# A change to a kernel

A Trainium2 kernel in raw Bass for eight cores. Each change is traced through the code before it is run; then its result is given, and at the end why.

## The inputs

From the reference program:

~~~python
D_MODEL = 1024
BATCH = 8
SEQ = 2048
DEPTH = 1
DEC_BATCH = 128
DEC_SEQ = 1
PAST_LEN = 16384
MIX = D_MODEL
POOL_WIDTH = MIX // 2
POOL_WINDOWS = (2, 4, 8, 16)
POOL_GROUPS = len(POOL_WINDOWS)
POOL_GROUP_W = POOL_WIDTH // POOL_GROUPS
POOL_HIST = max(POOL_WINDOWS) - 1
CONV_CH = MIX - POOL_WIDTH
CONV_K = 31
CONV_HIST = CONV_K - 1
IN_COLS = POOL_WIDTH + 2 * CONV_CH
N_MEM = 256
MEM_HEADS = 4
MEM_HEAD_DIM = D_MODEL // MEM_HEADS
D_FF = -(-8 * D_MODEL // (3 * 256)) * 256
EPS = 1e-6
def setup_inputs(seed: int = 0) -> dict:
    key = jax.random.key(seed)
    ks = jax.random.split(key, 32)
    f32 = jnp.float32
    def nrm(k, shape, scale=1.0):
        return jax.random.normal(k, shape, f32) * scale
    def gain(k, shape):
        return 1.0 + 0.05 * jax.random.normal(k, shape, f32)
    return {
        "x_prompt": nrm(ks[0], (BATCH, SEQ, D_MODEL)),
        "x_sample": nrm(ks[1], (DEC_BATCH, DEC_SEQ, D_MODEL)),
        "mem_prompt": nrm(ks[2], (BATCH, N_MEM, D_MODEL)),
        "state_pool": nrm(ks[3], (DEPTH, DEC_BATCH, POOL_HIST, POOL_WIDTH)),
        "state_conv": nrm(ks[4], (DEPTH, DEC_BATCH, CONV_HIST, CONV_CH), 0.5),
        "cache_mem_k": nrm(ks[5], (DEPTH, DEC_BATCH, N_MEM, MEM_HEADS, MEM_HEAD_DIM)),
        "cache_mem_v": nrm(ks[6], (DEPTH, DEC_BATCH, N_MEM, MEM_HEADS, MEM_HEAD_DIM)),
        "g_mix": gain(ks[7], (DEPTH, D_MODEL)),
        "w_in": nrm(ks[8], (DEPTH, D_MODEL, IN_COLS), D_MODEL ** -0.5),
        "pool_map_w": nrm(ks[9], (DEPTH, POOL_GROUPS, POOL_GROUP_W, POOL_GROUP_W), POOL_GROUP_W ** -0.5),
        "pool_map_b": nrm(ks[10], (DEPTH, POOL_WIDTH), 0.02),
        "pool_scale": gain(ks[11], (DEPTH, POOL_WIDTH)),
        "conv_dw_w": nrm(ks[12], (DEPTH, CONV_K, CONV_CH), CONV_K ** -0.5),
        "conv_dw_b": nrm(ks[13], (DEPTH, CONV_CH), 0.02),
        "conv_ln_g": gain(ks[14], (DEPTH, CONV_CH)),
        "conv_ln_b": nrm(ks[15], (DEPTH, CONV_CH), 0.02),
        "w_out": nrm(ks[16], (DEPTH, MIX, D_MODEL), MIX ** -0.5),
        "g_attn": gain(ks[17], (DEPTH, D_MODEL)),
        "g_mem": gain(ks[18], (DEPTH, D_MODEL)),
        "w_q": nrm(ks[19], (DEPTH, D_MODEL, D_MODEL), D_MODEL ** -0.5),
        "w_k": nrm(ks[20], (DEPTH, D_MODEL, D_MODEL), D_MODEL ** -0.5),
        "w_v": nrm(ks[21], (DEPTH, D_MODEL, D_MODEL), D_MODEL ** -0.5),
        "w_o": nrm(ks[22], (DEPTH, D_MODEL, D_MODEL), D_MODEL ** -0.5),
        "g_ffn": gain(ks[23], (DEPTH, D_MODEL)),
        "w_gate": nrm(ks[24], (DEPTH, D_MODEL, D_FF), D_MODEL ** -0.5),
        "w_up": nrm(ks[25], (DEPTH, D_MODEL, D_FF), D_MODEL ** -0.5),
        "w_down": nrm(ks[26], (DEPTH, D_FF, D_MODEL), D_FF ** -0.5),
        "g_final": gain(ks[27], (D_MODEL,)),
    }
~~~

## The kernel

This version passes the check below. Parts that the changes do not touch are left out, as marked.

~~~python
from contextlib import ExitStack
import numpy as np
import concourse.bass as bass
import concourse.mybir as mybir
from concourse.bass_utils import run_bass_kernel_spmd
F32 = mybir.dt.float32
BF16 = mybir.dt.bfloat16
AF = mybir.ActivationFunctionType
ALU = mybir.AluOpType
AX = mybir.AxisListType
D = 1024
SEQ = 2048
NS = 16
NMEM = 256
DFF = 2816
EPS = 1e-6
POOL_W = (2, 4, 8, 16)
CONV_K = 31
NCORES = 8
NT = NS + SEQ
TILES = ((0, 264), (264, 264), (528, 512), (1040, 512), (1552, 512))
QT = ((0, 1), (2,), (3,), (4,))
Q_OF = (0, 0, 1, 2, 3)
PROMPT = ((16, 248, 0), (0, 264, 248), (0, 512, 0), (0, 512, 0), (0, 512, 0))
ATT = (528, 1040, 1552, 16)
NU = 16
FFN_TILES = (2, 3, 4, 1, 0)
BLOCKS = ((0, 6), (6, 6), (12, 5), (17, 5))
NBK = len(BLOCKS)
C_GMIX, C_GATT, C_GFFN, C_GMEM, C_GFIN = 0, 8, 16, 24, 32
C_PB, C_PS, C_CB, C_LG, C_LB = 40, 44, 48, 52, 56
C_EPS, C_L16 = 60, 61
C_MASK = 64
C_IC = 96
C_WS = 160
C_CW = 288
C_CS = 416
NCON = 420
CONV_ORDER = np.arange(128).reshape(32, 4).T.ravel()
STAGE = {e: s for s, es in {
    "sample_sums": ("win_sp", "win_s", "ect", "ect_sum", "cy_s"),
    "softmax_stats": ("mx", "nb", "rc", "mx_s", "nb_s", "rc_s"),
    "norm_rstd": ("lnv", "rstd", "tln", "trs", "s_ln", "s_rstd"),
    "ln_steps": ("ln_mean", "ln_msq", "ln_var", "ln_sub"),
# ... lines 45 to 50 left out
class Signals:
    def __init__(self, nc, es):
        self.nc, self.es = nc, es
        self.sem, self.count, self.value, self.counting = {}, {}, {}, True
    def build(self):
        self.count, self.counting = {}, False
    def up(self, name, *key, by=1):
        stage = STAGE.get(name, name)
        if stage not in self.sem:
            self.sem[stage] = self.es.enter_context(self.nc.semaphore(stage))
        self.count[stage] = self.count.get(stage, 0) + by
        self.value[(name,) + key] = self.sem[stage], self.count[stage]
        return self.sem[stage], by
    def dma(self, name, *key):
        return self.up(name, *key, by=16)
    def at(self, *key):
        return (None, 1) if self.counting else self.value[key]
    def last(self, name):
        return self.sem[name], self.count[name]
class Counting:
    def __getattr__(self, name):
        return lambda *a, **k: self
class Banks:
    def __init__(self):
        self.next, self.freed_by, self.of = 0, {}, {}
    def take(self, freed_by, skip=(), tag=None):
        while self.next in skip:
            self.next = (self.next + 1) % 8
        b = self.next
        self.next = (b + 1) % 8
        old = self.freed_by.get(b)
        self.freed_by[b] = freed_by
        self.of[tag or freed_by] = b
        return b, old
def hcol(t):
    return 16 if t == 4 else TILES[t][0]
def norm_cols(key):
    if key[0] == "mem":
        return 0, NMEM
    if key[0] == "n2":
        return ATT[key[1]], 512
    return TILES[key[1]]
NORMS = ([("n1", 0), ("n1", 1), ("n1", 2), ("n1", 3), ("mem", 0), ("n1", 4)] + [("n2", a) for a in range(4)]
         + [("n3", t) for t in FFN_TILES] + [("n4", t) for t in FFN_TILES])
NORM_BEFORE = {k: NORMS[i - 1] for i, k in enumerate(NORMS) if i}
FFN_STEPS = [(bk, t, j) for bk in range(NBK) for t in FFN_TILES for j in range(BLOCKS[bk][1])]
TILE_STEPS = [(bk, t) for bk in range(NBK) for t in FFN_TILES]
GATES = [(0, 0), (0, 1), (1, 0), (1, 1), (0, 2), (1, 2), (0, 3), (1, 3)] + [(t, j) for t in (2, 3, 4) for j in range(4)]
WIN_AT = (0, 0, 1, 1)
def adder(key):
    if key in (("n1", 0), ("n1", 1)):
        return "sums"
    return "addg" if key == ("mem", 0) or key == ("n3", 2) or key[0] == "n2" and key[1] else "addv"
def late(t):
    return t <= 2
def acc_of(key):
    return 1 if key == ("n4", 0) else 2 if key[0] == "mem" else 0
def acc_before(key):
    before = [k for k in NORMS[:NORMS.index(key)] if acc_of(k) == acc_of(key) and adder(k) != "sums"]
    return before[-1] if before else None
def p_slot(n):
    return n % 2 if n < 4 else (2, 0, 1)[(n - 4) % 3]
P_BEFORE = {n: max([i for i in range(n) if p_slot(i) == p_slot(n)], default=None) for n in range(NU)}
def build_program():
    nc = bass.Bass("TRN2", target_bir_lowering=False)
    def din(name, shape):
        return nc.dram_tensor(name, list(shape), F32, kind="ExternalInput").ap()
    def dout(name, shape):
        return nc.dram_tensor(name, list(shape), F32, kind="ExternalOutput").ap()
    x_d = din("x", [128, 8, NT])
    mem_d = din("mem", [128, 8, NMEM])
    sp_d = din("sp", [128, 4, 15, NS])
    sc_d = din("sc", [128, 4, 30, NS])
    ck_d = din("ck", [NS, 128, 8, NMEM])
    cv_d = din("cv", [NS, 128, 2, D])
    w_in_d = din("w_in", [128, 12, 8, 128])
    wmap_d = din("wmap", [128, 4, 128])
    w_out_d = din("w_out", [128, 8, 8, 128])
    w_q_d = din("w_q", [128, 8, D])
    w_qt_d = din("w_qt", [128, 8, D])
    w_k_d = din("w_k", [128, 8, 8, 128])
    w_v_d = din("w_v", [128, 8, D])
    w_o_d = din("w_o", [128, 8, D])
    w_f_d = din("w_ffn", [22, 128, 3 * D])
    con_d = din("consts", [128, NCON])
    id_d = din("ident", [128, 128])
    y_d = dout("y", [128, 8, NT])
    pp_d = dout("pool_p", [128, 4, 15])
    ps_d = dout("pool_s", [128, 4, 15, NS])
    cp_d = dout("conv_p", [128, 4, 30])
    cs_d = dout("conv_s", [128, 4, 30, NS])
    ko_d = dout("k_out", [128, 8, NMEM])
    vo_d = dout("v_out", [128, 8, NMEM])
    with ExitStack() as es:
        arena = es.enter_context(nc.sbuf_tensor("arena", [128, 212736 // 2], BF16))[:]
        ps_t = es.enter_context(nc.psum_tensor("ps", [128, 8, 512], F32))
        signals = Signals(nc, es)
        def buf(off, nbytes, dtype=BF16, pattern=None, **kw):
            a = arena[:, off // 2:(off + nbytes) // 2]
            if dtype != BF16:
                a = a.bitcast(dtype)
            return a.rearrange(pattern, **kw) if pattern else a
        X = buf(0, 66048, F32, "p (k t) -> p k t", k=8)
        H = buf(66048, 33024, BF16, "p (k t) -> p k t", k=8)
        con = buf(99072, 1680, F32)
        pbs = buf(102800, 16, F32)
        cyp = buf(102816, 256, F32, "p (c b) -> p c b", c=4)
        idb = buf(100752, 256)
        ones = buf(101008, 256)
        onesf = buf(101264, 512, F32)
        wmap = buf(101776, 1024, BF16, "p (g d) -> p g d", g=4)
        F = 103168
        w_in = buf(F, 24576, BF16, "p (j k n) -> p j k n", j=12, k=8)
        w_out = buf(F + 24576, 16384, BF16, "p (d k n) -> p d k n", d=8, k=8)
        R = buf(F + 40960, 17280, BF16, "p (d q c x) -> p d q c x", d=2, q=4, c=2)
        G = buf(F + 58240, 4352, BF16, "p (c x) -> p c x", c=4)
        a = buf(F + 62592, 8432, F32, "p (c x) -> p c x", c=4)
        pt = buf(F + 71024, 4216, F32, "p (i x) -> p i x", i=2)
        sg = buf(F + 75240, 4096, F32, "p (i x) -> p i x", i=2)
        diag = buf(F + 79336, 8192, BF16, "p (g k j) -> p g k j", g=16, k=8)
        cy = buf(F + 87528, 8448, F32, "p (c x) -> p c x", c=4)
        cm = buf(F + 95976, 4224, F32, "p (i x) -> p i x", i=2)
        gl = buf(F + 100200, 512, F32, "p (c x) -> p c x", c=4)
        ss = buf(F + 100712, 640, F32, "p (k b) -> p k b", k=10)
        sqc = H[:, 0:4, 1552:2064]
        mnt = H[:, 4:8, 1552:2064].rearrange("p i (j m) -> p i j m", j=2)
        sc = X[:, 0:4, 1552:2048].rearrange("p c (t b) -> p c t b", b=NS)
        sp = X[:, 4:8, 1552:1808].rearrange("p c (t b) -> p c t b", b=NS)
        r2 = X[:, 4:6, 1808:2064]
        mem = buf(F + 32768, 8192, F32, "p (k m) -> p k m", k=8)
        ect = buf(F + 95976, 1984, F32, "p (t b) -> p t b", b=NS)
        wst = buf(F + 95976 + 2048, 2048, F32, "p (c t b) -> p c t b", c=4, b=NS)
        cys = buf(F + 101416, 256, F32, "p (c b) -> p c b", c=4)
        sq = buf(F + 102400, 4096, F32, "p (i x) -> p i x", i=2)
        acc0 = buf(F + 106496, 2048, F32)
        sm_ = buf(F + 108544, 1024, F32)
        w_k = buf(F, 16384, BF16, "p (j k n) -> p j k n", j=8, k=8)
        w_q = buf(F, 16384, BF16, "p (k n) -> p k n", k=8)
        w_o = buf(F, 16384, BF16, "p (k n) -> p k n", k=8)
        KT = buf(F + 16384, 4096, BF16, "p (k m) -> p k m", k=8)
        VT = KT
        kst = buf(F + 20480, 4096, F32, "p (i m) -> p i m", i=4)
        qz = buf(F + 20480, 4096, BF16, "p (k x) -> p k x", k=8)
        ring = buf(F + 24576, 12288, BF16, "p (i x) -> p i x", i=3)
        vst = buf(F + 36864, 4096, F32, "p (i m) -> p i m", i=4)
        pz = buf(F + 36864, 4096, BF16, "p (k x) -> p k x", k=8)
        w_qt = buf(F + 40960, 16384, BF16, "p (k n) -> p k n", k=8)
        N = buf(F + 40960, 16384, BF16, "p (k n) -> p k n", k=8)
        M = buf(F + 57344, 16384, BF16, "p (k n) -> p k n", k=8)
        w_v = buf(F + 73728, 16384, BF16, "p (k n) -> p k n", k=8)
        pT = buf(F + 90112, 8192, BF16, "p (k x) -> p k x", k=8)
        pr = [buf(F + o, 2048) for o in (98304, 100352, 86016)]
        stat = sm_[:, 0:48].rearrange("p (i w h) -> p i w h", i=3, w=4)
        rs16 = sm_[:, 48:64]
        st_s = sm_[:, 64:68]
        p_s = buf(F + 69632, 512)
        o_s = buf(F + 70144, 512)
        oT = buf(F + 70656, 512, BF16, "p (c x) -> p c x", c=2)
        WSLOT = ((73728, 79872, 57344, 63488, 40960, 47104), (90112, 24576, 30720, 0, 6144, 12288))
        wg = [[buf(F + o, 2048, BF16, "p (k n) -> p k n", k=8) for o in s] for s in WSLOT]
        wu = [[buf(F + o + 2048, 2048, BF16, "p (k n) -> p k n", k=8) for o in s] for s in WSLOT]
        wd = [[buf(F + o + 4096, 2048) for o in s] for s in WSLOT]
        wj = [[buf(F + o, 6144) for o in s] for s in WSLOT]
        fsg = buf(F + 86016, 4096, F32, "p (i x) -> p i x", i=2)
        inter = [buf(F + o, 6144, BF16, "p (j x) -> p j x", j=6) for o in (18432, 96256)]
        acc1 = buf(F + 53248, 2048, F32)
        acc = (acc0, acc1, sm_)
        late_scale = (pt[:, 0, 0:264], pt[:, 1, 0:264], r2)
        epsc = con[:, C_EPS:C_EPS + 1]
        def col(c, n=1):
            return con[:, c:c + n]
        def bank(i):
            return ps_t[:, i, :]
        def bank16(i):
            return ps_t[:, i, :].bitcast(BF16).rearrange("p (f t) -> p f t", f=8)
        def small(i):
            return ps_t[:, i, 0:128].rearrange("p (k b) -> p k b", k=8)
        def unit_cols(n):
            c0 = ATT[n // 4] + 128 * (n % 4)
            return slice(c0, c0 + 128)
        def j_loads():
            return [(bk, j) for bk, (j0, nj) in enumerate(BLOCKS) for j in range(nj)]
        banks_of = {}
        def B_(*key):
            return banks_of["of"][key]
        def tensor_program(e, S):
# ... lines 237 to 239 left out
            def bank_for(*freed_by, tag=None):
                b, old = banks.take(freed_by, skip, tag)
                if old:
                    e.wait_ge(*S.at(*old))
                return b
            def group(out, pairs):
                n = len(pairs)
                for i, (l, r) in enumerate(pairs):
                    ins = e.matmul(out=out, lhsT=l, rhs=r, start=(i == 0), stop=(i == n - 1))
                return ins
            def norm_sum(key):
                n = norm_cols(key)[1]
                b = bank_for("lnv", *key)
                if adder(key) == "sums":
                    for k in range(8):
                        e.wait_ge(*S.at("sq", *key, k))
                        e.matmul(out=bank(b)[:, 0:n], lhsT=onesf, rhs=sq[:, k % 2, 0:n], start=(k == 0), stop=(k == 7)).then_inc(
                            *S.up("sums", *key, k))
                    return
                e.wait_ge(*S.at(adder(key), *key, 7))
                e.matmul(out=bank(b)[:, 0:n], lhsT=onesf, rhs=acc[acc_of(key)][:, 0:n], start=True, stop=True).then_inc(
                    *S.up("sum", *key))
            def token_sums(at):
                key = ("n2", at)
                b = bank_for("tln", at)
                e.wait_ge(*S.at(adder(key), *key, 7))
                for u in range(4):
                    i = e.matmul(out=bank(b)[:, u:u + 1], lhsT=acc0[:, 128 * u:128 * u + 128], rhs=onesf[:, 0:1], start=True,
                                 stop=True)
                i.then_inc(*S.up("tsum", at))
            def w_in_pair(t, j):
                n, h0 = TILES[t][1], hcol(t)
                rhs = [H[:, k, h0:h0 + n] for k in range(8)]
                if t == 0:
                    e.wait_ge(*S.at("w_in%d" % j))
                b = bank_for("glu", t, j)
                for k in range(8):
                    if j == 0:
                        e.wait_ge(*S.at("h", "n1", t, k))
                    i = e.matmul(out=bank(b)[:, 0:n], lhsT=w_in[:, 2 * j, k, :], rhs=rhs[k], start=(k == 0), stop=(k == 7))
                i.then_inc(*S.up("v_ps", t, j))
                b = bank_for("gr" if late(t) else "sig", t, j)
                group(bank(b)[:, 0:n], [(w_in[:, 2 * j + 1, k, :], rhs[k]) for k in range(8)]).then_inc(*S.up("g_ps", t, j))
            def w_in_a(t):
                n, h0 = TILES[t][1], hcol(t)
                for j in range(4):
                    if t == 0 and j % 2 == 0:
                        e.wait_ge(*S.at("w_in%d" % (4 + j // 2)))
                    b = bank_for("a_dv" if late(t) else "a_sb", t, j)
                    group(bank(b)[:, 0:n], [(w_in[:, 8 + j, k, :], H[:, k, h0:h0 + n]) for k in range(8)]).then_inc(
                        *S.up("a_ps", t, j))
            def pool_map(q):
                for t in QT[q]:
                    n, h0 = TILES[t][1], hcol(t)
                    for g in range(4):
                        b = bank_for("pm", t, g)
                        if t == 0 and g == 0:
                            e.wait_ge(*S.at("wmap"))
                        if t == 0:
                            e.wait_ge(*S.at("pooled_s", g))
                        e.wait_ge(*S.at("pooled", q, g))
                        e.matmul(out=bank(b)[:, 0:n], lhsT=wmap[:, g, :], rhs=H[:, g, h0:h0 + n], start=True,
                                 stop=True).then_inc(*S.up("pm_ps", t, g))
            def conv(q, cs=range(4)):
                for c in cs:
                    b = bank_for("cyv", QT[q][-1], c)
                    if q == 0 and c == 0:
                        e.wait_ge(*S.at("diag"))
                    e.wait_ge(*S.at("rc%d" % (c // 2), q, 3))
                    for k in range(8):
                        for h in range(4):
                            i = e.matmul(out=bank(b)[32 * h:32 * h + 32, :], lhsT=diag[:, 4 * c + h, k, :],
                                         rhs=R[:, c // 2, h, c % 2, 4 * k:4 * k + 512], start=(k == 0), stop=(k == 7))
                    i.then_inc(*S.up("conv_ps", q, c))
            def ln_sums(t):
                n, h0 = TILES[t][1], hcol(t)
                b = bank_for("ln_mean", t)
                if t == 0:
                    e.wait_ge(*S.at("cys_cast"))
                e.wait_ge(*S.at("cyv", t, 3))
                group(bank(b)[:, 0:n], [(ones, H[:, 4 + c, h0:h0 + n]) for c in range(4)]).then_inc(*S.up("ln_ps", t, 0))
                b = bank_for("ln_var", t)
                e.wait_ge(*S.at("lsq", t, 3))
                group(bank(b)[:, 0:n], [(ones, sqc[:, c, 0:n]) for c in range(4)]).then_inc(*S.up("ln_ps", t, 1))
            def w_out_part(t, ds):
                n, h0 = TILES[t][1], hcol(t)
                for d in ds:
                    if d == 0:
                        e.wait_ge(*S.at("pm", t, 3))
                        e.wait_ge(*S.at("mixb", t, 3))
                    if t == 0 and d % 4 == 0:
                        e.wait_ge(*S.at("w_out%d" % (d // 4)))
                    b = bank_for("xo", t, d)
                    group(bank(b)[:, 0:n], [(w_out[:, d, k, :], H[:, k, h0:h0 + n]) for k in range(8)]
                          ).then_inc(*S.up("o_ps", t, d))
            def memory_rows(js, w, name, ready):
                for j in js:
                    if j % 2 == 0 and name == "k":
                        e.wait_ge(*S.at("w_k%d" % (j // 2)))
                    if j == 0:
                        if name == "v":
                            e.wait_ge(*S.at(ready))
                        e.wait_ge(*S.at("h", "mem", 0, 7))
                    b = bank_for(name + "_st", j)
                    group(bank(b)[:, 0:256], [(w(k, j), mnt[:, k // 2, k % 2, :]) for k in range(8)]
                          ).then_inc(*S.up(name + "_ps", j))
            def fold_k():
                e.wait_ge(*S.at("w_qt"))
                e.wait_ge(*S.at("KT", 7))
                for d in range(8):
                    for half in range(2):
                        b = bank_for(("Ma", "Mv")[half], d)
                        for hh in range(2):
                            h = 2 * half + hh
                            i = group(bank(b)[:, 256 * hh:256 * hh + 256],
                                      [(w_qt[:, 2 * h + ec, d * 128:(d + 1) * 128], KT[:, 2 * h + ec, :]) for ec in range(2)])
                        i.then_inc(*S.up("M_ps", d, half))
            def fold_v():
                e.wait_ge(*S.at("w_o"))
                e.wait_ge(*S.at("VT", 7))
                for i8 in range(8):
                    h, mc = i8 // 2, i8 % 2
                    for half in range(2):
                        b = bank_for(("Na", "Nv")[half], i8)
                        group(bank(b), [(VT[:, 2 * h + ec, mc * 128:mc * 128 + 128],
                                         w_o[:, 2 * h + ec, half * 512:(half + 1) * 512]) for ec in range(2)]).then_inc(
                            *S.up("N_ps", i8, half))
            def scores(n):
                if n == 0:
                    e.wait_ge(*S.at("Ma", 7))
                    e.wait_ge(*S.at("Mv", 7))
                if n % 4 == 0:
                    e.wait_ge(*S.at("h2", n // 4))
                for half in range(2):
                    b = bank_for("ex", n, 2 * half + 1)
                    group(bank(b), [(H[:, k, unit_cols(n)], M[:, k, half * 512:(half + 1) * 512]) for k in range(8)]).then_inc(
                        *S.up("s_ps", n, half))
            def turn(n):
                b = bank_for("pT", n)
                if n == 0:
                    e.wait_ge(*S.at("idb"))
                e.wait_ge(*S.at("prob", n, 3))
                for i8 in range(8):
                    i = e.transpose(out=bank16(b)[:, i8, :], in_=pr[p_slot(n)][:, i8 * 128:(i8 + 1) * 128], identity=idb)
                i.then_inc(*S.up("t_ps", n))
            def values(at):
                if at == 0:
                    e.wait_ge(*S.at("Na", 7))
                    e.wait_ge(*S.at("Nv", 7))
                e.wait_ge(*S.at("pT", 4 * at + 3))
                for d in range(8):
                    b = bank_for("xa", at, d)
                    group(bank(b), [(N[:, i8, d * 128:(d + 1) * 128], pT[:, i8, :]) for i8 in range(8)]).then_inc(
                        *S.up("av_ps", at, d))
# ... lines 394 to 405 left out
            def sample_turn():
                b = bank_for("pz")
                e.wait_ge(*S.at("p_s"))
                for mc in range(2):
                    i = e.transpose(out=bank16(b)[:, mc, :], in_=p_s[:, mc * 128:mc * 128 + 128], identity=idb)
                i.then_inc(*S.up("ts_ps"))
# ... lines 412 to 422 left out
            def sample_o_turn():
                b = bank_for("oT")
                e.wait_ge(*S.at("o_s"))
                for c in range(2):
                    i = e.transpose(out=bank16(b)[:, c, :], in_=o_s[:, c * 128:c * 128 + 128], identity=idb)
                i.then_inc(*S.up("to_ps"))
            def sample_out():
                b = bank_for("xs")
                e.wait_ge(*S.at("oT"))
                for d in range(8):
                    i = group(small(b)[:, d, :], [(w_o[:, i8, d * 128:(d + 1) * 128],
                                                   oT[:, i8 % 2, 32 * (i8 // 2):32 * (i8 // 2) + 16]) for i8 in range(8)])
                i.then_inc(*S.up("xs_ps"))
# ... lines 436 to 535 left out
            def down(bk, t, i):
                nj, n = BLOCKS[bk][1], TILES[t][1]
                e.wait_ge(*S.at("inter", bk, t, nj - 1))
                for d in range(8):
                    b = bank_for("xf", bk, t, d)
                    group(bank(b)[:, 0:n], [(wd[bk % 2][j][:, d * 128:(d + 1) * 128], inter[i % 2][:, j, 0:n]) for j in range(nj)]
                          ).then_inc(*S.up("d_ps", bk, t, d))
# ... lines 543 to 582 left out
        def scalar_program(e, S):
# ... lines 584 to 610 left out
            def sigmoid(t, j):
                n = TILES[t][1]
                i = GATES.index((t, j))
                if late(t):
                    e.wait_ge(*S.at("gr", t, j))
                    e.activation(out=sg[:, i % 2, 0:n], in_=sg[:, i % 2, 0:n], func=AF.Sigmoid).then_inc(*S.up("sig", t, j))
                else:
                    e.wait_ge(*S.at("g_ps", t, j))
                    e.wait_ge(*S.at("glu", *GATES[i - 2]))
                    e.activation(out=sg[:, i % 2, 0:n], in_=bank(B_("sig", t, j))[:, 0:n], func=AF.Sigmoid).then_inc(
                        *S.up("sig", t, j))
            def a_copies(t):
                c0, n, o = PROMPT[t]
                for j in range(4):
                    e.wait_ge(*S.at("a_ps", t, j))
                    src = bank(B_("a_sb", t, j))
                    if j == 0:
                        e.wait_ge(*S.at("a_halo", Q_OF[t]))
                    e.activation(out=a[:, j, 15 + o:15 + o + n], in_=src[:, c0:c0 + n], func=AF.Copy).then_inc(
                        *S.up("a_sb", t, j))
            def conv_copy(q, cs=range(4)):
                for c in cs:
                    e.wait_ge(*S.at("conv_ps", q, c))
                    src = bank(B_("cyv", QT[q][-1], c))
                    e.wait_ge(*S.at("a_ps", QT[q][-1], 3))
                    if q and c == 0:
                        e.wait_ge(*S.at("mixb", QT[q - 1][-1], 3))
                    for t in QT[q]:
                        c0, n, o = PROMPT[t]
                        y0 = 264 * (t == 1) + c0
# ... lines 641 to 644 left out
            def conv_sample():
                e.wait_ge(*S.at("cyp"))
                e.activation(out=cy[:, :, 0:NS], in_=cyp, func=AF.Copy).then_inc(*S.up("cy_sample"))
                e.activation(out=H[:, 4:8, 0:NS], in_=cyp, func=AF.Copy).then_inc(*S.up("cys_cast"))
            def ln_squares(t):
                n, y0 = TILES[t][1], 264 * (t == 1)
                for c in range(4):
                    e.wait_ge(*S.at("cyv", t, c))
                    if t == 0 and c == 0:
                        e.wait_ge(*S.at("cy_sample"))
                    if t > 0 and c == 0:
                        e.wait_ge(*S.at("ln_ps", t - 1, 1))
                    e.activation(out=sqc[:, c, 0:n], in_=cy[:, c, y0:y0 + n], func=AF.Square).then_inc(*S.up("lsq", t, c))
            def ln_rstd(t):
                n, y0 = TILES[t][1], 264 * (t == 1)
                r = cm[:, 1, y0:y0 + n]
                e.wait_ge(*S.at("ln_var", t))
                e.activation(out=r, in_=r, func=AF.Ln, bias=epsc, scale=1.0).then_inc(*S.up("ln_ln", t))
                e.wait_ge(*S.at("ln_ln", t))
                e.activation(out=r, in_=r, func=AF.Exp, scale=-0.5).then_inc(*S.up("ln_rstd", t))
            def ln_silu(t):
                n, y0, h0 = TILES[t][1], 264 * (t == 1), hcol(t)
                for c in range(4):
                    e.wait_ge(*S.at("ln_y", t, c))
                    e.activation(out=H[:, 4 + c, h0:h0 + n], in_=cy[:, c, y0:y0 + n], func=AF.Silu, scale=col(C_LG + c),
                                 bias=col(C_LB + c)).then_inc(*S.up("mixb", t, c))
            def mapped(t):
                n, h0 = TILES[t][1], hcol(t)
                for g in range(4):
                    e.wait_ge(*S.at("pm_ps", t, g))
                    if t == 0 and g == 0:
                        e.wait_ge(*S.at("pbs"))
                    e.activation(out=H[:, g, h0:h0 + n], in_=bank(B_("pm", t, g))[:, 0:n], func=AF.Identity,
                                 scale=col(C_PS + g), bias=pbs[:, g:g + 1]).then_inc(*S.up("pm", t, g))
            def memory_copy(js, name, stage, store):
                for j in js:
                    e.wait_ge(*S.at(name + "_ps", j))
                    if j >= 4:
                        e.wait_ge(*S.at(store + "%d" % (j % 4), name, j - 4))
                        e.wait_ge(*S.at({"k": "KT", "v": "VT"}[name], j - 4))
                    e.activation(out=stage[:, j % 4, :], in_=bank(B_(name + "_st", j))[:, 0:256], func=AF.Copy).then_inc(
                        *S.up(name + "_st", j))
            def token_rstd(at):
                r = rs16[:, 4 * at:4 * at + 4]
                e.wait_ge(*S.at("tsum", at))
                e.activation(out=r, in_=bank(B_("tln", at))[:, 0:4], func=AF.Ln, scale=1.0 / D, bias=epsc).then_inc(
                    *S.up("tln", at))
                e.wait_ge(*S.at("tln", at))
                e.activation(out=r, in_=r, func=AF.Exp, scale=-0.5, bias=col(C_L16)).then_inc(*S.up("trs", at))
# ... lines 694 to 704 left out
            def turned(n):
                e.wait_ge(*S.at("t_ps", n))
                if n % 4 == 0 and n:
                    e.wait_ge(*S.at("av_ps", n // 4 - 1, 7))
                u = n % 4
                e.activation(out=pT[:, :, 128 * u:128 * u + 128], in_=bank16(B_("pT", n)), func=AF.Copy).then_inc(*S.up("pT", n))
# ... lines 711 to 876 left out
        def vector_program(e, S):
            def norm_rows(key, gain, dst, src=None, ks=range(8)):
                c0, n = norm_cols(key)
                src = X if src is None else src
                e.wait_ge(*S.at("rstd", *key))
                for k in ks:
                    e.scalar_tensor_tensor(out=dst(k), in0=src[:, k, c0:c0 + n], scalar=col(gain + k),
                                           in1=acc[acc_of(key)][:, 0:n], op0=ALU.mult, op1=ALU.mult).then_inc(
                        *S.up("h", *key, k))
            def h_late(t):
                c0, n = TILES[t]
                for k in range(8):
                    if t < 2 and k == 0:
                        e.wait_ge(*S.at("x%d" % t))
                    if t == 2 and k % 4 == 0:
                        e.wait_ge(*S.at("x2%s" % "ab"[k // 4]))
                    e.tensor_scalar(out=H[:, k, c0:c0 + n], in0=X[:, k, c0:c0 + n], scalar1=col(C_GMIX + k), scalar2=None,
                                    op0=ALU.mult).then_inc(*S.up("h", "n1", t, k))
            def by_scale(t, out, src):
                r = late_scale[t]
                if t == 2:
                    out, src = [v.rearrange("p (i x) -> p i x", i=2) for v in (out, src)]
                return e.tensor_tensor(out=out, in0=src, in1=r, op=ALU.mult)
            def gate(t, j):
                n, i = TILES[t][1], GATES.index((t, j))
                e.wait_ge(*S.at("g_ps", t, j))
                if j == 0:
                    e.wait_ge(*S.at("rstd", "n1", t))
                if i >= 2:
                    e.wait_ge(*S.at("glu", *GATES[i - 2]))
                by_scale(t, sg[:, i % 2, 0:n], bank(B_("gr", t, j))[:, 0:n]).then_inc(*S.up("gr", t, j))
            def a_late(t):
                c0, n, o = PROMPT[t]
                r = late_scale[t]
                for j in range(4):
                    e.wait_ge(*S.at("a_ps", t, j))
                    src = bank(B_("a_dv", t, j))
                    if t == 2 and j == 0:
                        e.wait_ge(*S.at("a_halo", 1))
                    if t == 0:
                        e.tensor_tensor(out=sp[:, j, 15, :], in0=src[:, 0:NS], in1=r[:, 0:NS], op=ALU.mult).then_inc(
                            *S.up("as", j))
                    out = a[:, j, 15 + o:15 + o + n]
                    if t == 2:
                        by_scale(t, out, src).then_inc(*S.up("a_dv", t, j))
                    else:
                        e.tensor_tensor(out=out, in0=src[:, c0:c0 + n], in1=r[:, c0:c0 + n], op=ALU.mult).then_inc(
                            *S.up("a_dv", t, j))
            def h1(t):
                h0, n = hcol(t), TILES[t][1]
                if t == 4:
                    e.wait_ge(*S.at("o_ps", 1, 7))
                norm_rows(("n1", t), C_GMIX, lambda k: H[:, k, h0:h0 + n])
            def h3(t, ks=range(8)):
                c0, n = TILES[t]
                if t >= 2:
                    e.wait_ge(*S.at("s_ps", 4 * (t - 2) + 3, 1))
                else:
                    e.wait_ge(*S.at("s_ps", 15, 1))
                norm_rows(("n3", t), C_GFFN, lambda k: H[:, k, c0:c0 + n], ks=ks)
            def final(t):
                c0, n = TILES[t]
                norm_rows(("n4", t), C_GFIN, lambda k: X[:, k, c0:c0 + n])
            def glu(t, j):
                c0, n, o = PROMPT[t]
                e.wait_ge(*S.at("v_ps", t, j))
                e.wait_ge(*S.at("sig", t, j))
                v = bank(B_("glu", t, j))
                s = sg[:, GATES.index((t, j)) % 2, :]
                if late(t):
                    by_scale(t, s[:, 0:TILES[t][1]], s[:, 0:TILES[t][1]]).then_inc(*S.up("sr", t, j))
                    e.wait_ge(*S.at("sr", t, j))
                if t == 0:
                    if j == 0:
                        e.wait_ge(*S.at("g0"))
                    e.tensor_tensor(out=sc[:, j, 30, :], in0=v[:, 0:NS], in1=s[:, 0:NS], op=ALU.mult).then_inc(
                        *S.up("glu_s", j))
                if t >= 2:
                    e.wait_ge(*S.at("rc%d" % (j // 2), Q_OF[t] - 1, 3))
                    e.tensor_copy(out=G[:, j, 0:30], in_=G[:, j, 512:542]).then_inc(*S.up("g_halo", t, j))
                if t == 4:
                    e.tensor_tensor(out=gl[:, j, :], in0=v[:, 480:512], in1=s[:, 480:512], op=ALU.mult).then_inc(
                        *S.up("gl", j))
                if t >= 2:
                    e.wait_ge(*S.at("g_halo", t, j))
                e.tensor_tensor(out=G[:, j, 30 + o:30 + o + n], in0=v[:, c0:c0 + n], in1=s[:, c0:c0 + n], op=ALU.mult
                                ).then_inc(*S.up("glu", t, j))
            def ln_stats(t):
                n, y0 = TILES[t][1], 264 * (t == 1)
                mean, var = cm[:, 0, y0:y0 + n], cm[:, 1, y0:y0 + n]
                if t == 0:
                    e.wait_ge(*S.at("cy_s", 3))
                    e.wait_ge(*S.at("pooled_s", 3))
                e.wait_ge(*S.at("ln_ps", t, 0))
                e.tensor_scalar(out=mean, in0=bank(B_("ln_mean", t))[:, 0:n], scalar1=1.0 / 512, scalar2=None,
                                op0=ALU.mult).then_inc(*S.up("ln_mean", t))
                e.wait_ge(*S.at("ln_mean", t))
                e.tensor_tensor(out=var, in0=mean, in1=mean, op=ALU.mult).then_inc(*S.up("ln_msq", t))
                e.wait_ge(*S.at("ln_msq", t))
                e.wait_ge(*S.at("ln_ps", t, 1))
                e.scalar_tensor_tensor(out=var, in0=bank(B_("ln_var", t))[:, 0:n], scalar=1.0 / 512, in1=var,
                                       op0=ALU.mult, op1=ALU.subtract).then_inc(*S.up("ln_var", t))
            def ln_centre(t):
                n, y0 = TILES[t][1], 264 * (t == 1)
                for c in range(4):
                    e.wait_ge(*S.at("lsq", t, c))
                    y = cy[:, c, y0:y0 + n]
                    e.tensor_tensor(out=y, in0=y, in1=cm[:, 0, y0:y0 + n], op=ALU.subtract).then_inc(*S.up("ln_sub", t, c))
            def ln_scale(t):
                n, y0 = TILES[t][1], 264 * (t == 1)
                e.wait_ge(*S.at("ln_rstd", t))
                for c in range(4):
                    e.wait_ge(*S.at("ln_sub", t, c))
                    y = cy[:, c, y0:y0 + n]
                    e.tensor_tensor(out=y, in0=y, in1=cm[:, 1, y0:y0 + n], op=ALU.mult).then_inc(*S.up("ln_y", t, c))
            def out_adds(t, ds):
                c0, n = TILES[t]
                for d in ds:
                    e.wait_ge(*S.at("o_ps", t, d))
                    x = X[:, d, c0:c0 + n]
                    e.tensor_tensor(out=x, in0=x, in1=bank(B_("xo", t, d))[:, 0:n], op=ALU.add).then_inc(*S.up("xo", t, d))
            def value_adds(at, between=None):
                c0 = ATT[at]
                for d in range(8):
                    if between:
                        between(d)
                    e.wait_ge(*S.at("av_ps", at, d))
                    x = X[:, d, c0:c0 + 512]
                    e.tensor_tensor(out=x, in0=x, in1=bank(B_("xa", at, d)), op=ALU.add).then_inc(*S.up("xa", at, d))
            def ffn_adds(bk, t):
                c0, n = TILES[t]
                for d in range(8):
                    e.wait_ge(*S.at("d_ps", bk, t, d))
                    x = X[:, d, c0:c0 + n]
                    e.tensor_tensor(out=x, in0=x, in1=bank(B_("xf", bk, t, d))[:, 0:n], op=ALU.add).then_inc(
                        *S.up("xf", bk, t, d))
            def h2(at, ready):
                c0 = ATT[at]
                for r in ready:
                    e.wait_ge(*S.at(*r))
                for k in range(8):
                    i = e.tensor_scalar(out=H[:, k, c0:c0 + 512], in0=X[:, k, c0:c0 + 512], scalar1=col(C_GATT + k), scalar2=None,
                                        op0=ALU.mult)
                i.then_inc(*S.up("h2", at))
            def memory_cast(js, name, stage, dst):
                for j in js:
                    e.wait_ge(*S.at(name + "_st", j))
                    e.tensor_copy(out=dst[:, j, :], in_=stage[:, j % 4, :]).then_inc(*S.up({"k": "KT", "v": "VT"}[name], j))
# ... lines 1025 to 1035 left out
            def probabilities(n):
                i = n % 3
                e.wait_ge(*S.at("ex", n, 3))
                e.reciprocal(out=stat[:, i, 3, :], in_=stat[:, i, 2, :]).then_inc(*S.up("rc", n))
                e.wait_ge(*S.at("rc", n))
                for h in range(4):
                    p = pr[p_slot(n)][:, h * 256:(h + 1) * 256]
                    e.tensor_scalar(out=p, in0=p, scalar1=stat[:, i, 3, h:h + 1], scalar2=None, op0=ALU.mult).then_inc(
                        *S.up("prob", n, h))
# ... lines 1045 to 1062 left out
            for i in range(1, 8):
                gate(*GATES[i])
                glu(*GATES[i - 1])
            glu(1, 3)
            h_late(2)
            chunk_adds(e, S, ("n1", 2), 1, 8)
            gate(2, 0)
            gate(2, 1)
            glu(2, 0)
            chunk_adds(e, S, ("n1", 3), 1, 4)
            gate(2, 2)
            glu(2, 1)
            chunk_adds(e, S, ("n1", 3), 4, 8)
            gate(2, 3)
            glu(2, 2)
            glu(2, 3)
            a_late(0)
            a_late(1)
            h1(3)
            norm_rows(("mem", 0), C_GMEM, lambda k: mnt[:, k // 2, k % 2, :], src=mem)
            glu(3, 0)
            ln_stats(0)
            ln_centre(0)
            ln_stats(1)
            ln_centre(1)
            glu(3, 1)
            ln_scale(0)
            glu(3, 2)
            ln_scale(1)
            glu(3, 3)
            a_late(2)
            out_adds(0, range(4))
# ... lines 1095 to 1101 left out
            h1(4)
            glu(4, 0)
            glu(4, 1)
            glu(4, 2)
            glu(4, 3)
            out_adds(2, range(4))
            ln_stats(3)
# ... lines 1109 to 1214 left out
        def gpsimd_program(e, S):
            def pooled(q, g):
                h0 = 16 if q == 0 else hcol(QT[q][0])
                w, src, x = POOL_W[g], pt[:, WIN_AT[g], :], a[:, g, :]
                if g == 0:
                    e.wait_ge(*S.at("a_ps", QT[q][-1], 3))
                e.wait_ge(*S.at("win", q, g))
                o = 15
# ... lines 1223 to 1233 left out
            def pooled_sample():
                e.wait_ge(*S.at("a_ps", 0, 3))
                for g in range(4):
                    e.wait_ge(*S.at("win_s", g))
                    e.tensor_scalar(out=wst[:, g, 0, :], in0=wst[:, g, 0, :], scalar1=1.0 / POOL_W[g], scalar2=None, op0=ALU.mult
                                    ).then_inc(*S.up("mean_s", g))
                    e.wait_ge(*S.at("mean_s", g))
                    e.tensor_tensor(out=H[:, g, 0:NS], in0=wst[:, g, 0, :], in1=sp[:, g, 15, :], op=ALU.subtract).then_inc(
                        *S.up("pooled_s", g))
            def windows(q, gs=range(4)):
                for g in gs:
                    w = POOL_W[g]
                    for t in QT[q]:
                        if not late(t):
                            e.wait_ge(*S.at("a_sb", t, g))
# ... lines 1249 to 1268 left out
            def a_halo(q):
                e.wait_ge(*S.at("pooled", q - 1, 3))
                e.tensor_copy(out=a[:, :, 0:15], in_=a[:, :, 512:527]).then_inc(*S.up("a_halo", q))
# ... lines 1272 to 1304 left out
            def adds(key, k1, k2):
                chunk_adds(e, S, key, k1, k2)
            def load_kv(i):
                if i >= 3:
                    e.wait_ge(*S.at("kv_used", i - 3))
                src = ck_d[i] if i < NS else cv_d[i - NS]
                e.dma_start(out=ring[:, i % 3, :], in_=src.rearrange("p c n -> p (c n)")).then_inc(*S.dma("kv%d" % (i % 3), i))
            def load_j(bk, j):
                if bk >= 2:
                    e.wait_ge(*S.at("d_ps", bk - 2, 0, 7))
                e.dma_start(out=wj[bk % 2][j], in_=w_f_d[BLOCKS[bk][0] + j]).then_inc(*S.dma("wj%d%d" % (bk % 2, j), bk))
            def load_w_in(i):
                e.dma_start(out=w_in[:, 2 * i:2 * i + 2], in_=w_in_d[:, 2 * i:2 * i + 2]).then_inc(*S.dma("w_in%d" % i))
            load_w_in(0)
            e.memset(onesf, 1.0).then_inc(*S.up("onesf"))
# ... lines 1320 to 1333 left out
            e.wait_ge(*S.at("w_in5"))
            e.dma_start(out=wmap, in_=wmap_d).then_inc(*S.dma("wmap"))
            e.dma_start(out=idb, in_=id_d).then_inc(*S.dma("idb"))
            e.dma_start(out=w_out[:, 0:4], in_=w_out_d[:, 0:4]).then_inc(*S.dma("w_out0"))
            sample_windows()
            pooled_sample()
            e.wait_ge(*S.at("h", "mem", 0, 7))
            e.dma_start(out=w_out[:, 4:8], in_=w_out_d[:, 4:8]).then_inc(*S.dma("w_out1"))
            windows(0)
            a_halo(1)
# ... lines 1344 to 1346 left out
            for i in range(4):
                e.wait_ge(*S.at("g_ps", 4, i))
                e.dma_start(out=w_k[:, 2 * i:2 * i + 2], in_=w_k_d[:, 2 * i:2 * i + 2]).then_inc(*S.dma("w_k%d" % i))
            a_halo(3)
            windows(3, (0, 1))
            e.wait_ge(*S.at("conv_ps", 3, 3))
            e.dma_start(out=w_qt, in_=w_qt_d).then_inc(*S.dma("w_qt"))
            windows(3, (2, 3))
            e.wait_ge(*S.at("k_ps", 7))
            e.dma_start(out=w_q, in_=w_q_d).then_inc(*S.dma("w_q"))
            for i in range(4):
                e.wait_ge(*S.at("kv_store%d" % i, "k", 4 + i))
            e.wait_ge(*S.at("KT", 7))
            e.memset(qz, 0.0).then_inc(*S.up("qz0"))
            e.wait_ge(*S.at("mixb", 4, 3))
            e.wait_ge(*S.at("pooled", 3, 3))
            e.dma_start(out=w_v, in_=w_v_d).then_inc(*S.dma("w_v"))
            e.wait_ge(*S.at("q_ps"))
            e.dma_start(out=w_o, in_=w_o_d).then_inc(*S.dma("w_o"))
            e.wait_ge(*S.at("o_ps", 4, 7))
            for i in range(3):
                load_kv(i)
            for n in range(NU):
                if n < 3:
                    adds(("n2", 1), max(3 * n, 1), min(3 * n + 3, 8))
                if n == 3:
                    e.wait_ge(*S.at("v_ps", 7))
                    load_j(0, 0)
                    load_j(0, 1)
                    for i in range(4):
                        e.wait_ge(*S.at("kv_store%d" % i, "v", 4 + i))
                    e.wait_ge(*S.at("VT", 7))
                    e.memset(pz, 0.0).then_inc(*S.up("pz0"))
                if n in (4, 5):
                    adds(("n2", 2), max(4 * n - 16, 1), 4 * n - 12)
                if n == 6:
                    adds(("n2", 3), 1, 8)
                if n == 10:
                    adds(("n3", 2), 1, 8)
                if n >= 2:
                    load_kv(n + 1)
                if n == 15:
                    e.wait_ge(*S.at("s_ps", 15, 1))
                    load_j(0, 2)
                    load_j(0, 3)
            load_kv(17)
            load_kv(18)
            e.wait_ge(*S.at("av_ps", 3, 7))
            load_j(0, 4)
            load_j(0, 5)
            load_kv(19)
            for i in range(20, 32):
                load_kv(i)
            load_j(1, 0)
            e.wait_ge(*S.at("kv_used", 31))
            load_j(1, 1)
            load_j(1, 2)
            e.wait_ge(*S.at("xs_ps"))
            load_j(1, 3)
            load_j(1, 4)
            load_j(1, 5)
            for bk in (2, 3):
                for j in range(BLOCKS[bk][1]):
                    load_j(bk, j)
        def sync_program(e, S):
            def load_x(t):
                c0, n = TILES[t]
                e.dma_start(out=X[:, :, c0:c0 + n], in_=x_d[:, :, c0:c0 + n]).then_inc(*S.dma("x%d" % t))
            def load_x_halves(t):
                c0, n = TILES[t]
                for i in range(2):
                    e.dma_start(out=X[:, 4 * i:4 * i + 4, c0:c0 + n], in_=x_d[:, 4 * i:4 * i + 4, c0:c0 + n]).then_inc(
                        *S.dma("x%d%s" % (t, "ab"[i])))
            def shifted(q):
                for c in (0, 2):
                    for t in QT[q]:
                        e.wait_ge(*S.at("glu", t, c + 1))
                    if q:
                        e.wait_ge(*S.at("conv_ps", q - 1, c + 1))
                    for s in range(4):
                        e.dma_start(out=R[32 * s:32 * s + 32, c // 2], in_=G[:, c:c + 2, s:s + 540]).then_inc(
                            *S.dma("rc%d" % (c // 2), q, s))
            e.dma_start(out=con, in_=con_d).then_inc(*S.dma("con"))
            load_x(0)
            e.wait_ge(*S.at("x0"))
            load_x(1)
            e.wait_ge(*S.at("w_in1"))
            load_x_halves(2)
            e.wait_ge(*S.at("x2b"))
            e.dma_start(out=sc[:, :, 0:30, :], in_=sc_d).then_inc(*S.dma("sc"))
            load_x_halves(3)
            shifted(0)
            e.wait_ge(*S.at("w_in5"))
            e.dma_start(out=mem, in_=mem_d).then_inc(*S.dma("mem"))
            e.dma_start(out=sp[:, :, 0:15, :], in_=sp_d).then_inc(*S.dma("sp"))
            e.wait_ge(*S.at("cy_s", 3))
            for i in range(4):
                e.dma_start(out=cyp[32 * i:32 * i + 32], in_=cys[i:128:4]).then_inc(*S.dma("cyp"))
            e.dma_start(out=cs_d, in_=sc[:, :, 1:31, :]).then_inc(*S.dma("cs"))
            e.wait_ge(*S.at("sp"))
            e.wait_ge(*S.at("as", 3))
            e.dma_start(out=ps_d, in_=sp[:, :, 1:16, :]).then_inc(*S.dma("ps"))
            shifted(1)
            e.wait_ge(*S.at("pooled_s", 3))
            e.wait_ge(*S.at("a_dv", 2, 3))
            e.wait_ge(*S.at("ps"))
            e.wait_ge(*S.at("cs"))
            load_x(4)
            shifted(2)
            shifted(3)
            e.wait_ge(*S.at("a_sb", 4, 3))
            e.dma_start(out=pp_d, in_=a[:, :, 512:527]).then_inc(*S.dma("pp"))
            e.wait_ge(*S.at("gl", 3))
            e.dma_start(out=cp_d, in_=gl[:, :, 2:32]).then_inc(*S.dma("cp"))
            for j in range(8):
                e.wait_ge(*S.at("k_st", j))
                e.dma_start(out=ko_d[:, j, :], in_=kst[:, j % 4, :]).then_inc(*S.dma("kv_store%d" % (j % 4), "k", j))
            for j in range(8):
                e.wait_ge(*S.at("v_st", j))
                e.dma_start(out=vo_d[:, j, :], in_=vst[:, j % 4, :]).then_inc(*S.dma("kv_store%d" % (j % 4), "v", j))
            for t in FFN_TILES:
                c0, n = TILES[t]
                e.wait_ge(*S.at("h", "n4", t, 3))
                e.dma_start(out=y_d[:, 0:4, c0:c0 + n], in_=X[:, 0:4, c0:c0 + n]).then_inc(*S.dma("y_store"))
                e.wait_ge(*S.at("h", "n4", t, 7))
                e.dma_start(out=y_d[:, 4:8, c0:c0 + n], in_=X[:, 4:8, c0:c0 + n]).then_inc(*S.dma("y_store"))
            for name in ("ps", "cs", "pp", "cp", "y_store", "kv_store0", "kv_store1", "kv_store2", "kv_store3"):
                e.wait_ge(*S.last(name))
        programs = (tensor_program, scalar_program, vector_program, gpsimd_program, sync_program)
        for program in programs:
            program(Counting(), signals)
        signals.build()
        with nc.Block() as block:
            @block.tensor
            def _(e):
                tensor_program(e, signals)
            @block.scalar
            def _(e):
                scalar_program(e, signals)
            @block.vector
            def _(e):
                vector_program(e, signals)
            @block.gpsimd
            def _(e):
                gpsimd_program(e, signals)
            @block.sync
            def _(e):
                sync_program(e, signals)
    return nc
_NC_CACHE = {}
def _rows(w):
    return np.ascontiguousarray(w.reshape(-1, 128, w.shape[-1]).transpose(1, 0, 2))
def _consts():
    c = np.zeros((128, NCON), np.float32)
    for g, w in enumerate(POOL_W):
        for t in range(16):
            c[:, C_IC + 16 * g + t] = 1.0 / min(w, t + 1)
    c[:, C_EPS] = EPS
    c[:, C_L16] = np.log(0.0625)
    c[:, C_MASK:C_MASK + 32] = np.tile(np.eye(32, dtype=np.float32), (4, 1))
    return c
# ... lines 1508 to 1512 left out
    def fm(v, n):
        return f(v).reshape(n, 128).T
# ... lines 1515 to 1555 left out
def _unrows(a):
    return np.ascontiguousarray(a.transpose(2, 1, 0).reshape(a.shape[2], -1))
def _state(a):
    return np.ascontiguousarray(a.transpose(3, 2, 1, 0).reshape(a.shape[3], a.shape[2], 512))
# ... lines 1560 to 1579 left out
~~~

## The check

Each version is built for the chip and then run in the instruction-level simulator with its race detector on. The run must end, and the outputs must be finite and agree with the reference within bounds. A version can fail by a data race, a semaphore race, a deadlock, NaN or inf, wrong values, a read of memory that it has not written, or a refusal by the build. The simulator fills memory that was never written with NaN and refuses most reads of bytes that still belong to an earlier tile.

## Change 1, to the kernel above

~~~diff
--- before.py
+++ after.py
@@ -162,7 +162,7 @@
         F = 103168
         w_in = buf(F, 24576, BF16, "p (j k n) -> p j k n", j=12, k=8)
         w_out = buf(F + 24576, 16384, BF16, "p (d k n) -> p d k n", d=8, k=8)
-        R = buf(F + 40960, 17280, BF16, "p (d q c x) -> p d q c x", d=2, q=4, c=2)
+        R = buf(F + 40960, 17280, BF16, "p (q c x) -> p q c x", q=4, c=4)
         G = buf(F + 58240, 4352, BF16, "p (c x) -> p c x", c=4)
         a = buf(F + 62592, 8432, F32, "p (c x) -> p c x", c=4)
         pt = buf(F + 71024, 4216, F32, "p (i x) -> p i x", i=2)
@@ -305,11 +305,11 @@
                     b = bank_for("cyv", QT[q][-1], c)
                     if q == 0 and c == 0:
                         e.wait_ge(*S.at("diag"))
-                    e.wait_ge(*S.at("rc%d" % (c // 2), q, 3))
+                    e.wait_ge(*S.at("shift", q, 3))
                     for k in range(8):
                         for h in range(4):
                             i = e.matmul(out=bank(b)[32 * h:32 * h + 32, :], lhsT=diag[:, 4 * c + h, k, :],
-                                         rhs=R[:, c // 2, h, c % 2, 4 * k:4 * k + 512], start=(k == 0), stop=(k == 7))
+                                         rhs=R[:, h, c, 4 * k:4 * k + 512], start=(k == 0), stop=(k == 7))
                     i.then_inc(*S.up("conv_ps", q, c))
             def ln_sums(t):
                 n, h0 = TILES[t][1], hcol(t)
@@ -952,7 +952,7 @@
                     e.tensor_tensor(out=sc[:, j, 30, :], in0=v[:, 0:NS], in1=s[:, 0:NS], op=ALU.mult).then_inc(
                         *S.up("glu_s", j))
                 if t >= 2:
-                    e.wait_ge(*S.at("rc%d" % (j // 2), Q_OF[t] - 1, 3))
+                    e.wait_ge(*S.at("shift", Q_OF[t] - 1, 3))
                     e.tensor_copy(out=G[:, j, 0:30], in_=G[:, j, 512:542]).then_inc(*S.up("g_halo", t, j))
                 if t == 4:
                     e.tensor_tensor(out=gl[:, j, :], in0=v[:, 480:512], in1=s[:, 480:512], op=ALU.mult).then_inc(
@@ -1418,14 +1418,12 @@
                     e.dma_start(out=X[:, 4 * i:4 * i + 4, c0:c0 + n], in_=x_d[:, 4 * i:4 * i + 4, c0:c0 + n]).then_inc(
                         *S.dma("x%d%s" % (t, "ab"[i])))
             def shifted(q):
-                for c in (0, 2):
-                    for t in QT[q]:
-                        e.wait_ge(*S.at("glu", t, c + 1))
-                    if q:
-                        e.wait_ge(*S.at("conv_ps", q - 1, c + 1))
-                    for s in range(4):
-                        e.dma_start(out=R[32 * s:32 * s + 32, c // 2], in_=G[:, c:c + 2, s:s + 540]).then_inc(
-                            *S.dma("rc%d" % (c // 2), q, s))
+                for t in QT[q]:
+                    e.wait_ge(*S.at("glu", t, 3))
+                if q:
+                    e.wait_ge(*S.at("conv_ps", q - 1, 3))
+                for s in range(4):
+                    e.dma_start(out=R[32 * s:32 * s + 32], in_=G[:, :, s:s + 540]).then_inc(*S.dma("shift", q, s))
             e.dma_start(out=con, in_=con_d).then_inc(*S.dma("con"))
             load_x(0)
             e.wait_ge(*S.at("x0"))
~~~

### Trace

1. Hunks, in the diff's order.
 - `R`: same offset F + 40960 and same 17280 bytes. The view goes from `(d q c x)`, d=2, q=4, c=2, to `(q c x)`, q=4, c=4.
 - `conv`: the wait `rc%d` (c // 2) becomes `shift`; the moving operand becomes `R[:, h, c, 4 * k:4 * k + 512]`.
 - `glu`, for t >= 2: the wait before the halo copy becomes `shift` at `Q_OF[t] - 1`.
 - `shifted`: two rounds of four DMAs with waits on `glu` and `conv_ps` at c + 1 become one round of four, with waits at index 3. Semaphores `rc0` and `rc1` give way to `shift`.

2. Shape of `R`. 17280 bytes are 8640 bf16, and 8640 / (4 * 4) = 540 for x. Before, 8640 / (2 * 4 * 2) was also 540. In `conv` the last slice is k = 7, columns 28 to 540, which ends exactly at x = 540. Indices h in 0..3 and c in 0..3 fit q=4 and c=4. No size grows.

3. Does the DMA put each channel where `conv` reads it? The destination `R[32 * s:32 * s + 32]` is [32, 4, 4, 540] and the source `G[:, :, s:s + 540]` is [128, 4, 540]; both hold 276480 elements. In flat order, destination (p, q, c, x) takes source partition 4p + q, block c, column x. Before, (p, q, c', x) of half d took partition 4p + q, block 2d + c'. So new `R[32s+p, h, c, x]` holds what old `R[32s+p, c // 2, h, c % 2, x]` held. The reader changed in the same way, and `diag[:, 4 * c + h, k, :]` is untouched. The values match for every c: c = 3, h = 2 formerly read half 1, q 2, block 1, and now reads q 2, block 3.

4. Is the new operand legal? On the destination side partitions come from dim 0 alone: 32 rows, with q, c and x all inside one row of 8640 elements. The Trainium skill's DMA page warns that an SBUF-side pattern must not step partitions in a later dim. The source's leading dim is the 128 partitions of `G`, followed by block step 544 and unit step. Pairing four source partitions with each of the 32 destination rows, in flat order, was already the case for the old [32, 4, 2, 540] against [128, 2, 540]; only the block count differs. Each row has unit-step runs of 540 elements, and s + 540 is at most 543, inside 544. The matmul still takes 128 partitions of a unit-step 512-column row.

5. Semaphore values. Per q there are four DMAs at 16 each, so `shift` at (q, 3) is 64, 128, 192, 256 for q = 0..3. Every wait uses index 3, the full count of its round. Can increments of round q + 1 help meet a wait for round q? `shifted(q + 1)` first waits `conv_ps` at (q, 3), which tensor raises after its waits on `shift` (q, 3) for all four c. It also waits `glu` (t, 3) for the t of round q + 1, and `glu(t, j)` waits `shift` (Q_OF[t] - 1, 3) for j = 0..3 before that increment. For t = 2 the vector waits for 64 and round 1 starts only after `glu` (2, 3); for t = 4 it waits for 192 and round 3 starts only after `glu` (4, 3). Round q is therefore fully landed before any increment of round q + 1, closed by both waits in `shifted`.

6. Name `shift`. The only `dma("shift", q, s)` is in `shifted`, and the readers look up keys ("shift", q, 3) with q in 0..3 for `conv` and 0..2 for `glu` (t = 2, 3, 4 give 0, 1, 2). The first pass records values because `at` returns a dummy while counting. Part of STAGE and several function bodies are left out; no printed line still names `rc0` or `rc1`.

7. Reads and overwrites of `G`. For round 0 sync waits `glu` (0, 3) and `glu` (1, 3). In GATES order these are the last two of the first eight, and the `glu` count is cumulative, so all blocks 0..3 of both tiles are in. For a later round, `glu` (t, 3) is the fourth of that tile, so blocks 0..3 are there. The vector overwrites the halo columns only after `shift` (q - 1, 3), when all four reads of the whole `G` have finished; its body write waits for `g_halo`. No block of `G` is written while a wide DMA reads it.

8. Overwrites of `R`. Round q writes all of `R` after `conv_ps` (q - 1, 3). Matmuls complete in program order and the `conv_ps` count is cumulative, so c = 0..3 have all been read. `w_qt` overlays the region only after `conv_ps` (3, 3). That order holds.

9. Do the later waits close a cycle? `glu(2, 0)` now needs round 0, hence `glu(1, 3)`, which vector issues before `h_late(2)`. That is earlier on its own queue, so this one is clear.

10. `glu(3, 0)` needs round 1: `glu(2, 3)`, earlier on vector, and `conv_ps` (0, 3), formerly (0, 1). Sync lines before it, such as the waits on `cy_s` and `as`, applied already. The new question is whether tensor needs `glu(3, 0)` before `conv` of round 0 at c = 2, 3. Their data need only `shift` (0, 3) and `diag`. The remaining route is a bank freed by ("glu", 3, 0), and a bank comes round only after up to eight takes. The very next vector call, `ln_stats(0)`, needs `ln_sums(0)`, which waits `cyv` (0, 3), so round 0 was due close to this point anyway. The tensor call order is in lines left out, so a small doubt stays.

11. `glu(4, 0)` needs round 2, hence `conv_ps` (1, 3) and `glu(3, 3)`. `out_adds(2, range(4))` follows the four `glu(4, j)` directly, and it needs `mixb` (2, 3), hence `ln_scale(2)` on vector. No printed call between `h1(4)` and `out_adds` is `ln_scale(2)`, so it stands before `h1(4)`, and it needs all of round 1's convolution. The wait is already met when vector arrives.

12. Round 3 has no `glu` consumer; it needs `glu` (4, 3) and `conv_ps` (2, 3). `conv(3)` waits for it. On sync, the store of `a` and everything later follow as before, so the queue is held until `glu` (4, 3) and round 2's last block.

13. Weighing. Layout, counts, reuse of `G` and reuse of `R` all close on printed lines. The riskiest new access is the four-block DMA into `R`, closed by `e.wait_ge(*S.at("conv_ps", q - 1, 3))` and the `shift` waits at index 3. The one residue is the unseen tensor order around `glu(3, 0)`, where a deadlock is possible but unlikely. The forecast is a pass.

Verdict before the run: it passes the check (chance of passing: 92 in 100).

### Result

The version passed the check. It also gave the right result on a Trainium2 chip.

## Why change 1 passed

A near version deadlocked:

~~~text
DeadlockException: Deadlock detected!
simulate(): machine quiescent with 5 timeline(s) still parked — deadlock:
  Core 0: DVE waits for SP, SP waits for DVE.
  Core 0: DVE is stuck at I-7700 (EventSemaphore, just before kernel.py:956): softmax_stats (Sem162) is 64 and must be >= 131. SP I-10069 (DMACopy, kernel.py:1426) would add 16, but comes 4 instructions after I-10065, where SP is stuck; 78 more instructions would add to it.
  Core 0: SP is stuck at I-10065 (EventSemaphore, just before kernel.py:1446): as (Sem151) is 0 and must be >= 4. DVE I-7756 (TensorTensor, kernel.py:917) would add 1, but comes 56 instructions after I-7700, where DVE is stuck; 3 more instructions would add to it.
[cut]
~~~

From that version to this one:

~~~diff
--- before.py
+++ after.py
@@ -306,5 +306,5 @@
                     if q == 0 and c == 0:
                         e.wait_ge(*S.at("diag"))
-                    e.wait_ge(*S.at("rc", q, 3))
+                    e.wait_ge(*S.at("shift", q, 3))
                     for k in range(8):
                         for h in range(4):
@@ -953,5 +953,5 @@
                         *S.up("glu_s", j))
                 if t >= 2:
-                    e.wait_ge(*S.at("rc", Q_OF[t] - 1, 3))
+                    e.wait_ge(*S.at("shift", Q_OF[t] - 1, 3))
                     e.tensor_copy(out=G[:, j, 0:30], in_=G[:, j, 512:542]).then_inc(*S.up("g_halo", t, j))
                 if t == 4:
@@ -1424,5 +1424,5 @@
                     e.wait_ge(*S.at("conv_ps", q - 1, 3))
                 for s in range(4):
-                    e.dma_start(out=R[32 * s:32 * s + 32], in_=G[:, :, s:s + 540]).then_inc(*S.dma("rc", q, s))
+                    e.dma_start(out=R[32 * s:32 * s + 32], in_=G[:, :, s:s + 540]).then_inc(*S.dma("shift", q, s))
             e.dma_start(out=con, in_=con_d).then_inc(*S.dma("con"))
             load_x(0)
~~~

The change merges the semaphores `rc0` and `rc1` into one, and the name of that one is where it could easily break. `up` does `stage = STAGE.get(name, name)`, and the printed `STAGE` puts `"rc"` under `softmax_stats`. So `S.dma("rc", q, s)` would share a semaphore with the softmax increments, including `S.up("rc", n)` in `probabilities`. Counts are assigned program by program, and `sync_program` is last in `programs`, so the softmax increments are counted first.

The message shows the result. `softmax_stats` is 64, which is round 0's four DMAs at 16. The wait wants 131, so 67 increments were counted ahead of those DMAs. The "78 more" agree: 67 plus the 11 DMAs after the named one (16 - 4 - 1).

DVE stops in `glu` at t = 2, j = 0, the first call with t >= 2 and the first to wait for round 0, before `probabilities` and `a_late(0)`. SP waits on `as`, which `a_late(0)` raises, so the two wait on each other.

`*S.dma("shift", q, s)` avoids this: no printed `STAGE` entry holds "shift", so on the printed lines round q ends at 64(q + 1) and only these DMAs raise it. The old names `rc0` and `rc1` were safe likewise. The single semaphore is also sound because `e.wait_ge(*S.at("conv_ps", q - 1, 3))` and the `glu` wait keep round q from starting until round q - 1 has landed in full. The rule comes from the code and the message.

The trace in hindsight. The forecast was right. Steps 5 and 8 decided the ordering: the rounds' counts 64, 128, 192, 256 do not mix, and `R` is reused only after `conv_ps` (q - 1, 3). Step 6 checked the name only by its `dma` call and its readers. It mentioned that part of `STAGE` is left out, but did not note that `up` maps names through it or that the printed part already claims "rc", which is the risk the near run exposes. Steps 10 and 11 rested partly on left-out call orders. Step 11's last sentence holds for `conv_ps` (1, 3); the printed lines do not show that round 2's DMAs have already landed when vector reaches `glu(4, 0)`, only that they can. The pass settles step 10's doubt about a deadlock near `glu(3, 0)` for this order.

To carry over. When a change renames or merges semaphores in code that maps names to shared semaphores, look the new name up in that map, and see which other increments are counted before its own.
